# Hand-over from the SSM output stage to the GLU: reload of Z from DRAM, bank release for the last conv down-projection, and tensor-engine warm-up

A Trainium2 kernel in raw Bass, reviewed for correctness before it was run.

## The reference

~~~python
import math
import jax, jax.numpy as jnp
from jax import lax
import numpy as np
D_MODEL = 1024
BATCH = 1
SEQ = 1024
DEPTH = 1
DEC_BATCH = 8
DEC_SEQ = 1
PAST_LEN = 8192
PAGE_SIZE = 128
MIX_WIDTH = D_MODEL
SSM_WIDTH = MIX_WIDTH // 2
CONV_WIDTH = MIX_WIDTH - SSM_WIDTH
SSM_GROUP = 16
N_SSM_GROUPS = SSM_WIDTH // SSM_GROUP
SSM_STATE = 64
CONV_K = 3
CONV_HEADS = 8
D_FF = 2816
IN_PROJ_WIDTH = SSM_WIDTH + 3 * CONV_WIDTH
EPS = 1e-6
DT_MIN = 1e-3
DT_MAX = 1e-1
kernel_name = "hymba_s5_shortconv_macaron_step"
def rmsnorm(x, g):
    xf = x.astype(jnp.float32)
    r = lax.rsqrt(jnp.mean(xf * xf, axis=-1, keepdims=True) + EPS)
    return (xf * r * g.astype(jnp.float32)).astype(x.dtype)
def swiglu(x, w_gate, w_up, w_down):
    return (jax.nn.silu(x @ w_gate) * (x @ w_up)) @ w_down
def s5_discretize(lam_re, lam_im, log_dt, b_re, b_im):
    f32 = jnp.float32
    dt = jnp.exp(log_dt.astype(f32))[:, None]
    lr = lam_re.astype(f32)
    li = lam_im.astype(f32)
    mag = jnp.exp(lr * dt)
    ab_re = mag * jnp.cos(li * dt)
    ab_im = mag * jnp.sin(li * dt)
    den = lr * lr + li * li
    nr = ab_re - 1.0
    ni = ab_im
    coef_re = ((nr * lr + ni * li) / den)[..., None]
    coef_im = ((ni * lr - nr * li) / den)[..., None]
    br = b_re.astype(f32)
    bi = b_im.astype(f32)
    bb_re = coef_re * br - coef_im * bi
    bb_im = coef_re * bi + coef_im * br
    return ab_re, ab_im, bb_re, bb_im
def _complex_affine_combine(e1, e2):
    a1r, a1i, b1r, b1i = e1
    a2r, a2i, b2r, b2i = e2
    return (a1r * a2r - a1i * a2i,
            a1r * a2i + a1i * a2r,
            a2r * b1r - a2i * b1i + b2r,
            a2r * b1i + a2i * b1r + b2i)
def s5_mixer(u, h0_re, h0_im, lam_re, lam_im, log_dt, b_re, b_im, c_re, c_im, d_skip, w_glu, b_glu):
    f32 = jnp.float32
    bsz, seq_len, _ = u.shape
    uf = u.astype(f32)
    ug = uf.reshape(bsz, seq_len, N_SSM_GROUPS, SSM_GROUP)
    ab_re, ab_im, bb_re, bb_im = s5_discretize(lam_re, lam_im, log_dt, b_re, b_im)
    bu_re = jnp.einsum('blgc,gpc->blgp', ug, bb_re)
    bu_im = jnp.einsum('blgc,gpc->blgp', ug, bb_im)
    h0r = h0_re.astype(f32)
    h0i = h0_im.astype(f32)
    bu_re = bu_re.at[:, 0].add(ab_re * h0r - ab_im * h0i)
    bu_im = bu_im.at[:, 0].add(ab_re * h0i + ab_im * h0r)
    a_re = jnp.broadcast_to(ab_re, bu_re.shape)
    a_im = jnp.broadcast_to(ab_im, bu_im.shape)
    _, _, x_re, x_im = lax.associative_scan(_complex_affine_combine, (a_re, a_im, bu_re, bu_im), axis=1)
    y = (jnp.einsum('blgp,gcp->blgc', x_re, c_re.astype(f32))
         - jnp.einsum('blgp,gcp->blgc', x_im, c_im.astype(f32)))
    y = y.reshape(bsz, seq_len, SSM_WIDTH) + d_skip.astype(f32) * uf
    z = jax.nn.gelu(y)
    out = z * jax.nn.sigmoid(z @ w_glu.astype(f32) + b_glu.astype(f32))
    return out.astype(u.dtype), x_re[:, -1], x_im[:, -1]
def short_conv_mixer(x_in, gate_b, gate_c, buf, conv_w):
    seq_len = x_in.shape[1]
    v = gate_c * x_in
    vp = jnp.concatenate([buf.astype(v.dtype), v], axis=1)
    z = conv_w[0] * vp[:, 0:seq_len]
    for k in range(1, CONV_K):
        z = z + conv_w[k] * vp[:, k:k + seq_len]
    return gate_b * z, vp[:, -(CONV_K - 1):]
def decoder_layer(x, h_re, h_im, conv_buf,
                  ffn1_norm, ffn1_w_gate, ffn1_w_up, ffn1_w_down,
                  mix_norm, w_in,
                  ssm_lambda_re, ssm_lambda_im, ssm_log_dt, ssm_b_re, ssm_b_im,
                  ssm_c_re, ssm_c_im, ssm_d, ssm_w_glu, ssm_b_glu,
                  conv_w, w_out,
                  ffn2_norm, ffn2_w_gate, ffn2_w_up, ffn2_w_down):
    h = x + 0.5 * swiglu(rmsnorm(x, ffn1_norm), ffn1_w_gate, ffn1_w_up, ffn1_w_down)
    p = rmsnorm(h, mix_norm) @ w_in
    u = p[..., :SSM_WIDTH]
    x_conv = p[..., SSM_WIDTH:SSM_WIDTH + CONV_WIDTH]
    gate_b = p[..., SSM_WIDTH + CONV_WIDTH:SSM_WIDTH + 2 * CONV_WIDTH]
    gate_c = p[..., SSM_WIDTH + 2 * CONV_WIDTH:]
    s_out, new_re, new_im = s5_mixer(u, h_re, h_im, ssm_lambda_re, ssm_lambda_im, ssm_log_dt,
                                     ssm_b_re, ssm_b_im, ssm_c_re, ssm_c_im, ssm_d, ssm_w_glu, ssm_b_glu)
    c_out, new_buf = short_conv_mixer(x_conv, gate_b, gate_c, conv_buf, conv_w)
    h = h + jnp.concatenate([s_out, c_out.astype(s_out.dtype)], axis=-1) @ w_out
    h = h + 0.5 * swiglu(rmsnorm(h, ffn2_norm), ffn2_w_gate, ffn2_w_up, ffn2_w_down)
    return h, new_re, new_im, new_buf
def setup_inputs(seed: int = 0) -> dict:
    key = jax.random.key(seed)
    ks = jax.random.split(key, 40)
    f32 = jnp.float32
    def nrm(k, shape, scale):
        return scale * jax.random.normal(k, shape, f32)
    n_idx = jnp.arange(SSM_STATE, dtype=f32)
    gp = (DEPTH, N_SSM_GROUPS, SSM_STATE)
    return {
        "x_prompt": nrm(ks[0], (BATCH, SEQ, D_MODEL), 1.0),
        "x_sample": nrm(ks[1], (DEC_BATCH, DEC_SEQ, D_MODEL), 1.0),
        "state_ssm_re": nrm(ks[2], (DEPTH, DEC_BATCH, N_SSM_GROUPS, SSM_STATE), 0.1),
        "state_ssm_im": nrm(ks[3], (DEPTH, DEC_BATCH, N_SSM_GROUPS, SSM_STATE), 0.1),
        "state_conv": nrm(ks[4], (DEPTH, DEC_BATCH, CONV_K - 1, CONV_WIDTH), 1.0),
        "ffn1_norm": 1.0 + nrm(ks[5], (DEPTH, D_MODEL), 0.02),
        "ffn1_w_gate": nrm(ks[6], (DEPTH, D_MODEL, D_FF), D_MODEL ** -0.5),
        "ffn1_w_up": nrm(ks[7], (DEPTH, D_MODEL, D_FF), D_MODEL ** -0.5),
        "ffn1_w_down": nrm(ks[8], (DEPTH, D_FF, D_MODEL), D_FF ** -0.5),
        "mix_norm": 1.0 + nrm(ks[9], (DEPTH, D_MODEL), 0.02),
        "w_in": nrm(ks[10], (DEPTH, D_MODEL, IN_PROJ_WIDTH), D_MODEL ** -0.5),
        "ssm_lambda_re": -0.5 + nrm(ks[11], gp, 0.01),
        "ssm_lambda_im": math.pi * n_idx + nrm(ks[12], gp, 0.01),
        "ssm_log_dt": jax.random.uniform(ks[13], (DEPTH, N_SSM_GROUPS), f32,
                                         minval=math.log(DT_MIN), maxval=math.log(DT_MAX)),
        "ssm_b_re": nrm(ks[14], (DEPTH, N_SSM_GROUPS, SSM_STATE, SSM_GROUP), (2 * SSM_GROUP) ** -0.5),
        "ssm_b_im": nrm(ks[15], (DEPTH, N_SSM_GROUPS, SSM_STATE, SSM_GROUP), (2 * SSM_GROUP) ** -0.5),
        "ssm_c_re": nrm(ks[16], (DEPTH, N_SSM_GROUPS, SSM_GROUP, SSM_STATE), SSM_STATE ** -0.5),
        "ssm_c_im": nrm(ks[17], (DEPTH, N_SSM_GROUPS, SSM_GROUP, SSM_STATE), SSM_STATE ** -0.5),
        "ssm_d": nrm(ks[18], (DEPTH, SSM_WIDTH), 1.0),
        "ssm_w_glu": nrm(ks[19], (DEPTH, SSM_WIDTH, SSM_WIDTH), SSM_WIDTH ** -0.5),
        "ssm_b_glu": nrm(ks[20], (DEPTH, SSM_WIDTH), 0.02),
        "conv_w": nrm(ks[21], (DEPTH, CONV_K, CONV_WIDTH), CONV_K ** -0.5),
        "w_out": nrm(ks[22], (DEPTH, MIX_WIDTH, D_MODEL), MIX_WIDTH ** -0.5),
        "ffn2_norm": 1.0 + nrm(ks[23], (DEPTH, D_MODEL), 0.02),
        "ffn2_w_gate": nrm(ks[24], (DEPTH, D_MODEL, D_FF), D_MODEL ** -0.5),
        "ffn2_w_up": nrm(ks[25], (DEPTH, D_MODEL, D_FF), D_MODEL ** -0.5),
        "ffn2_w_down": nrm(ks[26], (DEPTH, D_FF, D_MODEL), D_FF ** -0.5),
        "final_norm": 1.0 + nrm(ks[27], (D_MODEL,), 0.02),
    }
def reference(x_prompt, x_sample, state_ssm_re, state_ssm_im, state_conv,
              ffn1_norm, ffn1_w_gate, ffn1_w_up, ffn1_w_down,
              mix_norm, w_in,
              ssm_lambda_re, ssm_lambda_im, ssm_log_dt, ssm_b_re, ssm_b_im,
              ssm_c_re, ssm_c_im, ssm_d, ssm_w_glu, ssm_b_glu,
              conv_w, w_out,
              ffn2_norm, ffn2_w_gate, ffn2_w_up, ffn2_w_down,
              final_norm):
    n_prompt = x_prompt.shape[0]
    hp = x_prompt
    hs = x_sample
    p_re, p_im, p_conv, s_re, s_im, s_conv = [], [], [], [], [], []
    for l in range(DEPTH):
        lw = (ffn1_norm[l], ffn1_w_gate[l], ffn1_w_up[l], ffn1_w_down[l],
              mix_norm[l], w_in[l],
              ssm_lambda_re[l], ssm_lambda_im[l], ssm_log_dt[l], ssm_b_re[l], ssm_b_im[l],
              ssm_c_re[l], ssm_c_im[l], ssm_d[l], ssm_w_glu[l], ssm_b_glu[l],
              conv_w[l], w_out[l],
              ffn2_norm[l], ffn2_w_gate[l], ffn2_w_up[l], ffn2_w_down[l])
        zero_h = jnp.zeros((n_prompt, N_SSM_GROUPS, SSM_STATE), jnp.float32)
        zero_buf = jnp.zeros((n_prompt, CONV_K - 1, CONV_WIDTH), x_prompt.dtype)
        hp, r_p, i_p, b_p = decoder_layer(hp, zero_h, zero_h, zero_buf, *lw)
        hs, r_s, i_s, b_s = decoder_layer(hs, state_ssm_re[l], state_ssm_im[l], state_conv[l], *lw)
        p_re.append(r_p); p_im.append(i_p); p_conv.append(b_p)
        s_re.append(r_s); s_im.append(i_s); s_conv.append(b_s)
    y_prompt = rmsnorm(hp, final_norm)
    y_sample = rmsnorm(hs, final_norm)
    new_ssm_re_prompt = jnp.stack(p_re, axis=0)
    new_ssm_im_prompt = jnp.stack(p_im, axis=0)
    new_conv_prompt = jnp.stack(p_conv, axis=0)
    new_ssm_re_sample = jnp.stack(s_re, axis=0)
    new_ssm_im_sample = jnp.stack(s_im, axis=0)
    new_conv_sample = jnp.stack(s_conv, axis=0)
    return (y_prompt, y_sample, new_ssm_re_prompt, new_ssm_im_prompt, new_conv_prompt,
            new_ssm_re_sample, new_ssm_im_sample, new_conv_sample)
_drawn_inputs = setup_inputs
def setup_inputs(seed=0):
    import zlib
    import numpy as np
    out = dict(_drawn_inputs(seed))
    spreads = {}
    factors = {'ffn1_norm': 4.713,
     'ssm_lambda_re': 67.532,
     'ssm_c_re': 13.606,
     'ssm_c_im': 13.796,
     'ssm_b_glu': 171.934,
     'ffn2_norm': 8.0,
     'final_norm': 30.046,
     'ssm_w_glu': 4.26}
    for name, (base, spread) in spreads.items():
        noise = np.random.default_rng([zlib.crc32(name.encode()), seed]).standard_normal(out[name].shape)
        drawn = base * np.exp(spread * noise) if base else spread * noise
        out[name] = __import__('jax').numpy.asarray(drawn.astype(out[name].dtype))
    for name, factor in factors.items():
        out[name] = (out[name] * factor).astype(out[name].dtype)
    return out
~~~

## The kernel before

This version passed the check below.

Parts that the change does not touch are left out, as marked.

~~~python
from contextlib import ExitStack
import numpy as np
import concourse.bass as bass
from concourse import mybir
F32 = mybir.dt.float32
F32R = mybir.dt.float32r
ALU = mybir.AluOpType
ACT = mybir.ActivationFunctionType
P = 128
D = 1024
DC = D // P
SEQ = 1024
DEC = 8
S8 = 8
NK = SEQ // S8
NT = SEQ + DEC
TB = 3
TW = NT // TB
QW = TW // 4
NPAIR = TB * DC // 2
XN = TB * DC
FF = 2816
NF = FF // P
FO = 4
W = 512
WC = W // P
G = 32
GP = G // 2
C16 = 16
NS = 64
EPS = 1e-6
UC = DEC + NK + DEC
XC = DEC + 1 + NK + DEC
YC = DEC + NK
MAGIC = 12582912.0
TWO_PI = 2 * np.pi
PI_A = 6.28125
PI_B = round((TWO_PI - PI_A) * 2**19) / 2**19
PI_C = TWO_PI - PI_A - PI_B
# ... lines 40 to 46 left out
def plan():
# ... lines 48 to 76 left out
    for j in range(4):
        add(("y", j), j % 2)
    add("states", 0)
    add("vout", 1)
    for j in range(WC):
        add(("glu", j), j % 2, True)
    return units, weights
UNITS, WEIGHTS = plan()
FIRST_UP = {"1": WEIGHTS["up1"]}
UP = {"1": WEIGHTS["up1"][1]}
GATE = {"1": WEIGHTS["gate1"][1]}
WEIGHTED = [("u", j) for j in range(WC)]
for _c in range(WC):
    WEIGHTED += [("xc", _c), ("gc", _c), ("gb", _c)]
WEIGHTED += [("glu", j) for j in range(WC)]
DOWN1, DOWNC, DOWNS = 0, FO, FO + WC
TILES = TB * DC
def down_weights(d):
    special = {FO - 1: "last1"}
    return WEIGHTS[special[d]] if isinstance(d, int) and d in special else (2, d)
V_ITEMS = 2 * GP
V_BANKS = [list(range(b, min(b + 3, V_ITEMS))) for b in range(0, V_ITEMS, 3)]
Y_BANKS = [[0, 1, 2], [3, 4, 5], [6, 7]]
PAIRS = ((NF - FO) // 2, NF // 2)
PASSES = (2 * PAIRS[0], 2 * PAIRS[1])
FIRST = (0, PASSES[0])
PAIR0 = (0, PAIRS[0])
LAST_PAIR = (PAIRS[0] - 1, PAIRS[0] + PAIRS[1] - 1)
LAST_PASS = (PASSES[0] - 1, PASSES[0] + PASSES[1] - 1)
A11, A12, A21, A22, S1, S2, S3, S4 = range(8)
B13, B23, B11, B21, B22, T1, T2, T3, T4 = range(9)
PRODUCTS = {"V1a": (A11, B13, "v", True, False), "V1b": (A12, B23, "v", False, True),
# ... lines 109 to 113 left out
SUMS = ["U2", "C11", "U3", "C22", "U4", "C12", "C21"]
ORDER = ["V1a", "V1b", "M1", "M2", "M6", "M5", "M7", "V2a", "M3", "M4", "V2b"]
PLAIN = [(0, 0, "v"), (1, 0, "y"), (0, 1, "x"), (1, 1, "v"), (0, 2, "y"), (1, 2, "x")]
PLAIN_X = [(B13, B23), (B11, B21), (T2, B22)]
PLAIN_ORDER = [(n + i, half) for n in (0, 2, 4) for half in range(2) for i in range(2)]
BLOCKS = [(0, 0), (0, 1), (1, 2), (0, 2), (1, 1), (1, 0)]
UP_PLAIN = [(0, 2, "v"), (0, 0, "x"), (0, 1, "y"), (1, 2, "v"), (1, 0, "x"), (1, 1, "y")]
UP_ORDER = [(n, half) for n in range(6) for half in range(2)]
PLAINS = ((PLAIN, PLAIN_ORDER), (UP_PLAIN, UP_ORDER))
PLAIN_BLOCKS = [block[:2] for block in PLAIN]
UP_BLOCKS = [block[:2] for block in UP_PLAIN]
HI_ORDER = [A11, A12, S1, S2, S3, A21, S4, A22]
PLAIN_HI = [A11, A12, A21, A22]
MADE_ORDER = [S1, S2, S3, S4]
SUMS_AT = [(0, 6), (1, 2), (1, 6), (2, 2), (2, 6)]
OUT_ORDER = [6, 7, 8, 3, 4, 5, 0, 1, 2]
# ... lines 130 to 188 left out
QUARTERS = [n % 3 for n in range(4 * (LAST_PAIR[1] + 1))]
# ... lines 190 to 192 left out
T_MADE = ({T1: 3, T2: 5, T3: 7, T4: 9}, {T1: 10, T2: 11, T3: 12, T4: 13})
XU_ORDER = [T1, T3, T2, T4]
TILE_AFTER = [5 + 38 * n // TILES for n in range(TILES)]
ORDINARY_AFTER = [3 + 34 * n // TILES for n in range(TILES)]
def hybrid_trunk(nc, a, o):
    ctx = ExitStack()
    def sb(name, shape, dt=F32, stack=ctx):
        return stack.enter_context(nc.sbuf_tensor(name, shape, dt))
    def sem(name):
        return ctx.enter_context(nc.semaphore(name))
    def dram(name, shape):
        return nc.dram_tensor(name, shape, F32, kind="Internal").ap()
    with ctx:
        HT = sb("HT", [P, DC, NT])
# ... lines 207 to 212 left out
        XHX = sb("XHX", [P, 3, 4, TW], F32R, st)
        st2 = ExitStack()
        XLX = sb("XLX", [P, 3, 4, TW], F32R, st2)
        st2.close()
        XRX = sb("XRX", [P, 3, 4, TW], F32, st)
        DQH2 = sb("DQH2", [P, 512], F32R, st)
        st.close()
        RAW = sb("RAW", [P, 3, D])
        WH = sb("WH", [P, 3, D], F32R)
        WL = sb("WL", [P, 3, D], F32R)
        IDENT = sb("IDENT", [P, P])
        ONES = sb("ONES", [P, P])
        S = sb("S", [P, NT])
        T = sb("T", [P, NT])
        GAIN = sb("GAIN", [P, 3, DC])
        EPSC = sb("EPSC", [P, 1])
        CW = sb("CW", [P, 3, WC])
        BG = sb("BG", [P, WC])
        CBT = sb("CBT", [P, WC, 2 * DEC])
        VOUT = sb("VOUT", [P, WC, 16])
        SS = sb("SS", [P, S8 + 1, 2])
        RS = sb("RS", [P, S8 + 1])
        RQ = sb("RQ", [QW, 2 * TB, 4])
        LRI = sb("LRI", [P, 3, GP])
        TMP = sb("TMP", [P, 14, GP])
        AP8 = sb("AP8", [P, S8, 3, GP])
        DT = sb("DT", [32, GP])
        DM = sb("DM", [32, C16])
        st = ExitStack()
        XD = sb("XD", [DEC, D], F32, st)
        JUNK = sb("JUNK", [P, D], F32, st)
        st.close()
        WT = sb("WT", [P, GP, 2, P], F32, st)
        st.close()
        HHR = sb("over_HH", [P, 2, NT], F32, st)
# ... lines 248 to 250 left out
        HR = sb("HR", [P, 2, NT], F32, st)
        st.close()
        HH = sb("HH", [P, 2, NT], F32R)
        HL = sb("HL", [P, 2, NT], F32R)
        CB0 = [x[:, 0, 0:8 * P].rearrange("p (n g m) -> p n g m", g=2, m=P) for x in (HHR, HR)]
        st = ExitStack()
        PROD = sb("PROD", [P, 2, GP, C16], F32, st)
        st.close()
        CARR = sb("CARR", [P, 2, P], F32, st)
        CBUF = sb("CBUF", [16, W], F32, st)
# ... lines 261 to 267 left out
        R = sb("R", [P, NT])
        V = R
        st = ExitStack()
        BRAW = sb("BRAW", [P, 2, GP, C16], F32, st)
        PAR = sb("PAR", [96, P], F32, st)
        st.close()
        CS = sb("CS", [P, 2, P], F32, st)
# ... lines 275 to 278 left out
        AST = [sb(f"AST{n}", [P, 512], F32, st) for n in range(2)]
        st.close()
        SQ = sb("SQ", [P, NT])
# ... lines 282 to 284 left out
        CB = sb("CB", [P, GP, 2, 2, P], F32, st)
        Z = sb("Z", [P, 2, 8, YC], F32, st)
        st.close()
        ZH = sb("ZH", [P, WC, NT], F32R, st)
        ZL = sb("ZL", [P, WC, NT], F32R, st)
        st.close()
        sb("over_XH", [P, DC, NT], F32, st)
        LATE = []
# ... lines 293 to 298 left out
        WOH, WOL, WOR = [None] * 3, [None] * 3, [None] * 3
# ... lines 300 to 308 left out
        XHM = sb("XHM", [P, 6, 4, TW], F32R, st)
        st2 = ExitStack()
        XLM = sb("XLM", [P, 6, 4, TW], F32R, st2)
        st2.close()
        XRM = sb("XRM", [P, 6, 4, TW], F32, st)
        st.close()
        XH = sb("XH", [P, DC, NT], F32R)
        XL = sb("XL", [P, DC, NT], F32R)
        st = ExitStack()
        X = sb("X", [P, S8, D], F32, st)
        st.close()
        CA = sb("CA", [P, GP, 2, 9 * C16], F32, st)
        BD = sb("BD", [P, GP, 2, 2 * C16], F32, st)
        st2 = ExitStack()
        CL = sb("CL", [P, 2, 4, P], F32, st2)
        st2.close()
        BS = sb("BS", [P, GP, 2, P], F32, st)
# ... lines 326 to 328 left out
        KT = sb("KT", [32, GP, 15 * C16], F32, st)
        DTM = sb("DTM", [32, GP, C16], F32, st)
        st.close()
        U = sb("U", [P, G, UC], F32, st)
        XS = sb("XS", [P, 2 * GP, XC], F32, st)
        VPRE = sb("VPRE", [P, 2, NK], F32, st)
        DNEW = sb("DNEW", [P, 2, P], F32, st)
        st.close()
        ZT = sb("ZT", [P, WC, NT], F32, st)
        STO = sb("STO", [P, 4, P], F32, st)
        VO = sb("VO", [16, W], F32, st)
        st.close()
        OUT = sb("OUT", [P, 4, D], F32, st)
        st.close()
        UH, UL, UR = [None] * 8, [None] * 8, [None] * 8
# ... lines 344 to 360 left out
        GF = sb("GF", [P, D], F32, st2)
# ... lines 362 to 366 left out
        DQ = [(DQH0, DQL0, DQR0), (DQH1, DQL1, DQR1), (DQH2, DQL2, DQR2), (UH[S2], UL[S2], UR[S2]),
# ... lines 368 to 372 left out
        FIRST_X = {B13: (0, 2), B23: (4, 2), B11: (0, 1), B21: (4, 1), T2: (0, 0), B22: (4, 0)}
        FIRST_T = {T1: 0, T3: 1, T4: 2}
# ... lines 375 to 397 left out
        BANKS = [ctx.enter_context(nc.psum_tensor(f"bank_pair{n}", [P, 1024], F32)) for n in range(3)]
        AB = [[BANKS[0][:, 0:512], BANKS[0][:, 512:1024], BANKS[2][:, 0:512]],
              [BANKS[1][:, 0:512], BANKS[1][:, 512:1024], BANKS[2][:, 512:1024]]]
        DB = [ctx.enter_context(nc.psum_tensor(f"bank_down{b}", [P, 512], F32)) for b in range(2)]
        UD = dram("u_scratch", [W, NT])
        ZD = dram("z_scratch", [W, NT])
        CAD = dram("ca_scratch", [P, GP * 2, 9 * C16])
        BSD = dram("bs_scratch", [P, GP, 2, P])
        BDD = dram("bd_scratch", [P, GP, 2, 2 * C16])
# ... lines 407 to 467 left out
        y_tab = [sem(f"y_tab_{j}") for j in range(WC)]
        z_out = [sem(f"z_out_{j}") for j in range(WC)]
        zt_in = [sem(f"zt_in_{j}") for j in range(WC)]
        z_hi = sem("z_hi")
        z_ready = sem("z_ready")
# ... lines 473 to 501 left out
        block = ctx.enter_context(nc.Block())
        def cols(tb):
            return slice(tb * TW, (tb + 1) * TW)
        def norm_square(k, i):
            if i % 6 < 3:
                return SQ[:, (i % 6) * TW:(i % 6 + 1) * TW]
            return LATE[4 + i % 3][:, :] if k == 1 else S[:, cols(i % 3)]
        BANK = [{"x": AB[g][0], "y": AB[g][1], "v": AB[g][2]} for g in range(2)]
        def block_cols(e, tb):
            return cols(TB - 1 - tb) if e == 0 else cols(tb)
        def gated(e, block):
            return (S, T)[block[0]][:, block_cols(e, block[1])]
        def hidden(e, block):
            return HR[:, block[0], block_cols(e, block[1])]
        def h_block(p, n):
            return gated(ffn_of(p), UP_BLOCKS[n]) if p in PAIR0 else hidden(ffn_of(p), BLOCKS[n])
        def pair_of(k, m):
            return LATE[m % 4][:, :] if k == 1 else T[:, cols(m % 3)]
        def ring(i):
            return (S, T)[i % 6 // 3][:, (i % 3) * TW:(i % 3 + 1) * TW]
        OB = [(AB[0][0], AB[0][1]), (AB[1][0], AB[1][1]), (AB[0][2], AB[1][2])]
        alone = {
            DOWNC + WC - 1: ((AB[0][1], UNITS["states"]), (AB[0][2], UNITS["states"])),
            DOWNS: ((AB[1][1], UNITS[("glu", 1)]), (AB[1][2], UNITS[("glu", 1)])),
            DOWNS + 1: ((AB[0][1], UNITS[("glu", 2)]), (AB[0][2], UNITS[("glu", 2)])),
        }
        alone_order = [0, 1, 2, 3] * 5 + [0, 1, 0, 1]
        def down_bank(d, t):
            if not (isinstance(d, int) and d in alone):
                return DB[t % 2], TILES * d + t - 1
            n = alone_order[t]
            if n in alone_order[:t]:
                last = max(i for i in range(t) if alone_order[i] == n)
                return (DB[n] if n < 2 else alone[d][n - 2][0]), TILES * d + last + 1
            return (DB[n], TILES * d + t - 1) if n < 2 else alone[d][n - 2]
        def x_bank(s):
            if s < 6:
                return AB[1][1 + s % 2], s - 2 if s >= 2 else None
            return AB[1][2], s - 1
        def low_count(k, i):
            return xn_low, XN * k + i + 1
# ... lines 543 to 565 left out
        def z_store(eng, j, t):
            zg = ZD[j * P:(j + 1) * P, :].rearrange("(g c) n -> c g n", c=C16)
            eng.dma_start(zg[:, :, t * NK:(t + 1) * NK],
                          Z[t * C16:(t + 1) * C16, j % 2, :, DEC:YC]).then_inc(z_out[j], 16)
        def down_rows(w, f):
            return w[f * P:(f + 1) * P, :] if isinstance(f, int) else w[bass.ds(f * P, P), :]
        @block.sync
        def _(sp):
# ... lines 574 to 619 left out
            def load_quarter(n):
                p, q = divmod(n, 4)
                e = ffn_of(p)
                if QUARTERS[n] > 2:
                    sp.wait_ge(products, slot_done(LAST_PASS[e], (S2, S1)[QUARTERS[n] - 3]))
                elif n >= 3:
                    sp.wait_ge(pair_full, 6 * (n - 2))
                f = (FO, 0)[e] + 2 * (p - PAIR0[e])
# ... lines 628 to 667 left out
            sp.dma_start(CA[:, :, :, :].rearrange("p g r n -> p (g r) n"), CAD).then_inc(tables_in, 16)
            load(2, DOWNC, down_rows(a["w_out"][0], WC))
            wait_xn(sp, 1)
            for ri, name in enumerate(("state_ssm_re", "state_ssm_im")):
# ... lines 672 to 699 left out
            for c in range(1, WC):
                for what in ("gb",) if c == 1 else ("xc", "gc", "gb"):
                    load_named((what, c))
                load(2, DOWNC + c, down_rows(a["w_out"][0], WC + c))
            load_named(("glu", 0))
            load_named(("glu", 1))
            sp.wait_ge(t0_out, 16 * 16)
            sp.wait_ge(ca_out, 16)
            sp.wait_ge(down_full, last_tile(DOWNC + 2))
            ca_rows = CAD.rearrange("p (g r) n -> p g r n", r=2)
            for ri in range(2):
                for g2 in range(2):
                    half = slice(g2 * NS, (g2 + 1) * NS)
                    sp.dma_start(CB0[ri][half, :, g2, :], ca_rows[half, 0:4, ri, C16:]).then_inc(y_tab[0], 16)
            sp.wait_ge(scanned, 1)
            sp.dma_start(T0FIRST[0], T0D[:, 0:4]).then_inc(y_tab[0], 16)
            gates = UNITS[("gc", 3)]
            sp.wait_ge(banks_free[gates.slot], gates.full(2))
            sp.dma_start(T0FIRST[1], T0D[:, 4:8]).then_inc(y_tab[1], 16)
            last = UNITS[("gb", 3)]
            sp.wait_ge(banks_full[last.slot], last.full(2))
            for j in range(1, WC):
                q = slice(4 * j, 4 * j + 4)
                if j >= 2:
                    sp.dma_start(T0[:, q], T0D[:, q]).then_inc(y_tab[j], 16)
                for g2 in range(2):
                    half = slice(g2 * NS, (g2 + 1) * NS)
                    sp.dma_start(CB[half, q, :, g2, :].rearrange("p g r n -> p (g r) n"),
                                 CAD[half, 8 * j:8 * j + 8, C16:]).then_inc(y_tab[j], 16)
            def load_z(j):
                sp.wait_ge(z_out[j], 16 * 9)
                sp.dma_start(ZT[:, j, :], ZD[j * P:(j + 1) * P, :]).then_inc(zt_in[j], 16)
            for j in range(WC):
                if j == WC - 1:
                    states = UNITS["states"]
                    sp.wait_ge(banks_full[states.slot], states.full(2))
                    load_z(0)
                    load_z(1)
                unit = UNITS[("y", j)]
                sp.wait_ge(banks_free[unit.slot], unit.full(2))
                zg = ZD[j * P:(j + 1) * P, :].rearrange("(g c) n -> c g n", c=C16)
                for t in range(S8 // 2):
                    z_store(sp, j, t)
                with nc.allow_non_contiguous_dma(reason="32 bytes a row, small"):
                    sp.dma_start(zg[:, :, SEQ:NT], Z[0:C16, j % 2, :, 0:DEC]).then_inc(z_out[j], 16)
            load_z(2)
            load_z(3)
            load(2, DOWNS, down_rows(a["w_out"][0], 0))
            for n in range(3):
                sp.dma_start(WOR[n][:, :], down_rows(a["w_out"][0], n + 1)).then_inc(wo_in[n], 16)
            sp.wait_ge(st_out, 2)
            for ri, (ps, ss) in enumerate((("re_prompt", "re_sample"), ("im_prompt", "im_sample"))):
                sp.dma_start(o[ps][0, 0].rearrange("(g e) p -> g (e p)", e=2), STO[0:GP, 2 + ri, :]).then_inc(small_out, 16)
                sp.dma_start(o[ss][0].rearrange("b (g e) p -> (b g) (e p)", e=2), STO[:, ri, :]).then_inc(small_out, 16)
            sp.dma_start(o["conv_sample"][0, :, 1, :], VO[0:DEC, :]).then_inc(small_out, 16)
            sp.dma_start(o["conv_prompt"][0, 0], VO[DEC:DEC + 2, :]).then_inc(small_out, 16)
            for j in range(2, WC):
                load_named(("glu", j))
            for k in PLAIN_HI:
                load_unit(FIRST[1], k)
            sp.wait_ge(small_out, 16 * 7)
            sp.wait_ge(gate_done, TB * WC)
            load_unit(FIRST[1] + 1, A11)
            load_unit(FIRST[1] + 1, A12)
            sp.wait_ge(sums_done, 2 * NPAIR)
# ... lines 765 to 780 left out
        def _(pe):
# ... lines 782 to 789 left out
            def down_tile(d, par, tb, j):
                slot = down_weights(d)[0]
                out, free = down_bank(d, DC * tb + j)
                if isinstance(d, int) and d == 0 and tb == 0 and j < 2:
                    pe.wait_ge(par_free, 3)
                elif isinstance(free, Unit):
                    pe.wait_ge(banks_free[free.slot], free.full(2))
                else:
                    pe.wait_ge(down_free, free)
                out = out[:, 0:TW]
                m = slice(j * P, (j + 1) * P)
                product3(out, WH[:, slot, m], WL[:, slot, m], HH[:, par, cols(tb)], HL[:, par, cols(tb)], True, True
                         ).then_inc(down_full, 1)
            def down_start(d):
# ... lines 804 to 809 left out
            def project(unit, weight, xh=XH, xl=XL, k=DC, x_wait=None, down=None):
# ... lines 811 to 814 left out
                for tb in range(TB):
# ... lines 816 to 821 left out
                    for c in range(k):
                        m = slice(c * P, (c + 1) * P)
                        last = product3(out, WH[:, slot, m], WL[:, slot, m], xh[:, c, cols(tb)],
                                        xl[:, c, cols(tb)], c == 0, c == k - 1)
                        if c == k - 1:
                            last.then_inc(banks_full[unit.slot], 1)
                        if down is not None:
                            down_tile(down[0], down[1], tb, c)
            def project_two(units, weights, k, after):
                for tb in range(TB):
                    for unit in units:
                        bank_wait(unit, tb)
                    for group in (((0, 1),) if k > 0 and tb < TB - 1 else ((0,), (1,))):
# ... lines 835 to 838 left out
                        for c in range(DC):
# ... lines 840 to 842 left out
                            for n in group:
                                slot = weights[n][0]
                                last = product3(AB[units[n].slot][tb][:, 0:TW], WH[:, slot, m], WL[:, slot, m],
                                                XH[:, c, cols(tb)], XL[:, c, cols(tb)], c == 0, c == DC - 1)
                                if c == DC - 1:
                                    last.then_inc(banks_full[units[n].slot], 1)
# ... lines 849 to 877 left out
            pe.wait_ge(const_done, 3)
            def keep_clock(bank, times):
                for n in range(times):
                    pe.transpose(bank[:, (n % 4) * P:(n % 4 + 1) * P], IDENT[:, :], IDENT[:, :])
# ... lines 882 to 906 left out
            def parameters():
# ... lines 908 to 912 left out
                for ri in range(2):
# ... lines 914 to 917 left out
                    last.then_inc(par_full, 1)
            keep_clock(AB[0][0], 20)
            x_next((0, 1), (0,))
            x_next((2,), (1, 2))
# ... lines 922 to 1022 left out
            for n in range(TILES):
# ... lines 1024 to 1029 left out
                if (tb, m) in ((1, 5), (2, 7)):
                    norm_spread(1, tb - 1)
            keep_clock(AB[0][0], 12)
            norm_sums(None, 1, (10, 11))
            keep_clock(AB[0][0], 8)
            project_two((UNITS[("u", 0)], UNITS[("u", 1)]), (WEIGHTS[("u", 0)], WEIGHTS[("u", 1)]), 1,
                        {(0, 1, 4): lambda: norm_spread(1, 2)})
# ... lines 1037 to 1069 left out
            for c in range(WC):
                project(UNITS[("xc", c)], WEIGHTS[("xc", c)])
                project(UNITS[("gc", c)], WEIGHTS[("gc", c)], down=None if c == 0 else (DOWNC + c - 1, (c - 1) % 2))
                project(UNITS[("gb", c)], WEIGHTS[("gb", c)])
                if c == 0:
# ... lines 1075 to 1086 left out
            for j in range(WC):
# ... lines 1088 to 1090 left out
                for b, items in enumerate(Y_BANKS):
# ... lines 1092 to 1101 left out
                    last.then_inc(banks_full[unit.slot], 1)
            unit = UNITS["states"]
            bank_wait(unit, 2)
            for ri in range(2):
# ... lines 1106 to 1114 left out
            last.then_inc(banks_full[unit.slot], 3)
            d = DOWNC + 3
            down_start(d)
            for tb in range(TB):
                down_block(d, d % 2, tb)
            def out_tile2(n, tb, m):
                d = DOWNS + n
                if n == 0:
                    pe.wait_ge(w_split[2], DOWNS + 1)
                pe.wait_ge(wo_ready, 2 * n + 1)
                pe.wait_ge(h_ready, 3 * (DOWNS + 2 * n + 1) + tb + 1)
                out, free = down_bank(d, DC * tb + m)
                if isinstance(free, Unit):
                    pe.wait_ge(banks_free[free.slot], free.full(2))
                else:
                    pe.wait_ge(down_free, free)
                block = slice(m * P, (m + 1) * P)
                pairs = [(WH[:, 2, block], WL[:, 2, block])] if n == 0 else []
                pairs += [(WOH[i][:, block], WOL[i][:, block]) for i in ((0,), (1, 2))[n]]
                for x, (hi, lo) in enumerate(pairs):
                    last = product3(out[:, 0:TW], hi, lo, HH[:, x, cols(tb)], HL[:, x, cols(tb)], x == 0, x == 1)
                last.then_inc(down_full, 1)
            y3 = UNITS[("y", 3)]
            pe.wait_ge(banks_free[y3.slot], y3.full(2))
            keep_clock(AB[y3.slot][2], 12)
            zw = [(z_ready, 4), (z_ready, 8), (z_ready, 12)]
            for j in range(WC):
                if j == WC - 1:
                    for tb in range(TB):
                        for m in range(DC):
                            out_tile2(0, tb, m)
                    pe.wait_ge(down_free, TILES * DOWNS + 20)
                project(UNITS[("glu", j)], WEIGHTS[("glu", j)], ZH, ZL, WC, x_wait=zw if j == 0 else None)
            for tb in range(TB):
                for m in range(DC):
                    out_tile2(1, tb, m)
                    if (tb, m) in SUMS_AT:
                        norm_sums(UNITS[("glu", 3)], 2, (2 * SUMS_AT.index((tb, m)), 2 * SUMS_AT.index((tb, m)) + 1))
                    if (tb, m) in ((1, 5), (2, 7)):
                        norm_spread(2, tb - 1)
            pe.wait_ge(down_free, TILES * (DOWNS + 2))
            pe.wait_ge(banks_free[0], UNITS[("glu", 2)].full(2))
            pe.wait_ge(banks_free[1], UNITS[("glu", 3)].full(2))
            keep_clock(AB[0][0], 12)
            norm_sums(UNITS[("glu", 3)], 2, (10, 11))
            keep_clock(AB[0][0], 8)
            ffn_passes(1)
            p = LAST_PAIR[1]
# ... lines 1163 to 1183 left out
        def _(act):
# ... lines 1185 to 1191 left out
            def h_hi(d, par, tb, wait, reuse=True):
                act.wait_ge(*wait)
                if reuse and not (isinstance(d, int) and d < 2):
                    act.wait_ge(down_full, TILES * (d - 1))
                act.activation(HH[:, par, cols(tb)], T[:, cols(tb)], ACT.Copy).then_inc(hi_done, 1)
            def upper(k, i):
                tb, c = divmod(i, DC)
                act.wait_ge(xn_tmp, XN * k + i + 1)
                act.activation(XH[:, c, cols(tb)], ring(i), ACT.Copy).then_inc(xn_hi, 1)
            def spread(n, columns, src):
                act.wait_ge(spread_full, n + 1)
# ... lines 1203 to 1206 left out
            def unit_hi(t, k):
                e, n = stage(t)
                slot = slot_of(t, k)
                if k in (A11, A12):
# ... lines 1211 to 1214 left out
                    src = UR[slot]
                elif k in (A21, A22):
                    act.wait_ge(a_in[k], 16 * loads_count(t, k))
                    src = AST[k - 2]
# ... lines 1219 to 1224 left out
            def norm(k, d, free_unit):
                def squares(tb, first, last):
                    for c in range(first, last):
# ... lines 1228 to 1232 left out
                        if i >= 6:
                            act.wait_ge(acc_done, NPAIR * (k - 1) + (i - 6) // 2 + 1)
                        act.activation(norm_square(k, i), HT[:, c, cols(tb)], ACT.Square).then_inc(sq_done, 1)
                def root(tb):
                    n = TB * (k - 1) + tb
# ... lines 1238 to 1240 left out
                def spread_block(tb):
                    spread(S8 + 1 + TB * (k - 1) + tb, cols(tb), AB[1][tb][:, 0:TW])
                def uppers(first, last):
                    for i in range(first, last):
# ... lines 1245 to 1288 left out
            def ffn(which, down):
                ug, uu = UNITS["gate" + which], UNITS["up" + which]
                wg, wu = GATE[which], UP[which]
                def silu(f, blocks=range(TB)):
                    for tb in blocks:
# ... lines 1294 to 1296 left out
                        else:
                            take(act, ug, tb)
                            wait_xn(act, 0 if down == 0 else 2)
                        act.activation(S[:, cols(tb)], AB[0][tb][:, 0:TW], ACT.Silu).then_inc(banks_free[0], 1)
                def uppers(f, par):
                    for tb in range(TB):
# ... lines 1303 to 1517 left out
            def evict(unit, tb, dst):
                act.wait_ge(banks_full[unit.slot], unit.full(tb))
                take(act, unit, tb)
                act.activation(dst[:, cols(tb)], AB[unit.slot][tb][:, 0:TW], ACT.Copy).then_inc(banks_free[unit.slot], 1)
            def next_split(name):
                i = WEIGHTED.index(name)
# ... lines 1524 to 1527 left out
            for j in range(WC):
# ... lines 1529 to 1537 left out
                if j == 2:
                    split_hi(2, DOWNC, unit=unit)
                if j > 0:
                    next_split(WEIGHTED[j + 2])
# ... lines 1542 to 1565 left out
            for c in range(WC):
# ... lines 1567 to 1588 left out
                else:
                    act.wait_ge(h_ready, 3 * (DOWNC + c))
                    act.wait_ge(conv_step, 6 * c)
                act.activation(T[:, :], V[:, :], ACT.Copy, scale=CW[:, 2, c:c + 1]).then_inc(conv_in, 1)
                ends = V[:, 6 * NK:SEQ].rearrange("p (s k) -> p s k", k=NK)
                act.activation(VPRE[:, :, 1:NK], ends[:, :, 0:NK - 1], ACT.Copy).then_inc(conv_in, 1)
                if c >= 1:
                    split_hi(2, DOWNC + c, down=DOWNC + c - 1)
                act.activation(VOUT[:, c, 0:DEC], V[:, SEQ:NT], ACT.Copy).then_inc(conv_in, 1)
                act.activation(VOUT[:, c, DEC:DEC + 2], ends[:, :, NK - 1], ACT.Copy).then_inc(conv_in, 1)
# ... lines 1599 to 1609 left out
                for tb in range(TB):
                    h_hi(DOWNC + c, c % 2, tb, (banks_free[unit.slot], unit.full(tb)))
                if c in (0, WC - 1):
                    next_split(WEIGHTED[i + 4])
            for j in range(WC):
                unit = UNITS[("y", j)]
                if j >= 2:
                    act.wait_ge(z_out[j - 2], 16 * 9)
                for b, items in enumerate(Y_BANKS):
                    act.wait_ge(banks_full[unit.slot], unit.full(b))
# ... lines 1620 to 1624 left out
                for t in range(S8 // 2, S8):
                    z_store(act, j, t)
            unit = UNITS["states"]
            act.wait_ge(banks_full[unit.slot], unit.full(2))
            take(act, unit)
            act.activation(STO[:, 0:2, :].rearrange("p r n -> p (r n)"), AB[unit.slot][0][:, 0:2 * P], ACT.Copy)
            act.activation(STO[0:GP, 2:4, :].rearrange("p r n -> p (r n)"), AB[unit.slot][0][0:GP, 2 * P:4 * P], ACT.Copy
                           ).then_inc(banks_free[unit.slot], 3)
            act.wait_ge(banks_free[unit.slot], unit.full(2))
            act.nop().then_inc(st_out, 1)
            unit = UNITS["vout"]
            act.wait_ge(banks_full[unit.slot], unit.full(2))
            take(act, unit)
            act.activation(VO[:, :], AB[unit.slot][0][0:16, :], ACT.Copy).then_inc(banks_free[unit.slot], 3)
            act.wait_ge(banks_free[unit.slot], unit.full(2))
            act.nop().then_inc(st_out, 1)
            y3 = UNITS[("y", 3)]
            for tb in range(TB):
                for j in range(WC):
                    if tb == 0:
                        act.wait_ge(zt_in[j], 16)
                        act.wait_ge(z_out[j], 16 * 9)
                    act.activation(ZH[:, j, cols(tb)], ZT[:, j, cols(tb)], ACT.Copy).then_inc(z_hi, 1)
            split_hi(2, DOWNS, down=DOWNS - 1)
            for j in range(WC):
                unit = UNITS[("glu", j)]
                for tb in range(TB):
                    act.wait_ge(banks_full[unit.slot], unit.full(tb))
                    if j > 0:
                        act.wait_ge(gate_done, 3 * (j - 1) + tb + 1)
                    take(act, unit, tb)
                    act.activation(S[:, cols(tb)], AB[unit.slot][tb][:, 0:TW], ACT.Sigmoid, bias=BG[:, j:j + 1]
                                   ).then_inc(banks_free[unit.slot], 1)
                for tb in range(TB):
                    if j >= 2:
                        act.wait_ge(down_full, TILES * DOWNS + DC * (tb + 1))
                    h_hi(DOWNS + j, j % 2, tb, (gate_done, 3 * j + tb + 1), reuse=j < 2)
                if j < 2:
                    next_split(("glu", j + 2))
                    for n in ((0,), (1, 2))[j]:
# ... lines 1665 to 1718 left out
        def _(dve):
# ... lines 1720 to 1732 left out
            def h_lo(d, par, tb):
                dve.wait_ge(hi_done, 3 * d + tb + 1)
                dve.tensor_tensor(HL[:, par, cols(tb)], T[:, cols(tb)], f(HH[:, par, cols(tb)]), ALU.subtract
                                  ).then_inc(h_ready, 1)
            def add_tile(d, tb, j, scale):
                dve.wait_ge(down_full, TILES * d + DC * tb + j + 1)
                ht = HT[:, j, cols(tb)]
                tile = down_bank(d, DC * tb + j)[0][:, 0:TW]
                if scale == 1.0:
# ... lines 1742 to 1750 left out
            def scaled(k, i):
                tb, c = divmod(i, DC)
                if k < 2 and i >= 6:
                    dve.wait_ge(*low_count(k, i - 6))
                dve.scalar_tensor_tensor(ring(i) if k < 2 else x_raw(i), HT[:, c, cols(tb)], GAIN[:, k, c:c + 1], R[:, cols(tb)], ALU.mult,
                                         ALU.mult).then_inc(xn_tmp, 1)
            def lower(k, i):
                tb, c = divmod(i, DC)
                dve.wait_ge(xn_hi, XN * k + i + 1)
                dve.tensor_tensor(XL[:, c, cols(tb)], ring(i), f(XH[:, c, cols(tb)]), ALU.subtract
                                  ).then_inc(xn_low, 1)
            def normalised(k, tb, after={}, ahead=0):
# ... lines 1763 to 1814 left out
            def ffn(which, down):
                ug, uu = UNITS["gate" + which], UNITS["up" + which]
                wg, wu = GATE[which], UP[which]
                def mul(n, tb):
# ... lines 1819 to 1824 left out
                    else:
                        wait_xn(dve, 0 if down == 0 else 2)
                    dve.tensor_tensor(T[:, cols(tb)], AB[1][tb][:, 0:TW], S[:, cols(tb)], ALU.mult
                                      ).then_inc(banks_free[1], 1)
                def step(n, par):
# ... lines 1830 to 2065 left out
            def x_part(x, part):
                return f(x[:, part[0]:part[0] + 4, cols(part[1])])
            ordinary(0, 4)
            t_step(t_raw(0, T1), x_part(XH, b11), x_part(XL, b11), ALU.add)
# ... lines 2070 to 2113 left out
            for j in range(WC):
                next_lo(WEIGHTED[j + 2])
                if j == 2:
                    split_lo(2, DOWNC)
            unit = UNITS[("tab", 3)]
            dve.wait_ge(banks_free[unit.slot], unit.full(2))
# ... lines 2120 to 2133 left out
            for c in range(WC):
# ... lines 2135 to 2138 left out
                for tb in range(TB):
                    if c > 0:
                        add_block(DOWNC + c - 1, tb, 1.0, WEIGHTS[WEIGHTED[i + 2]] if tb == 1 else None)
                    dve.wait_ge(banks_full[gu.slot], gu.full(tb))
                    dve.wait_ge(banks_free[xu.slot], xu.full(tb))
                    if c > 0:
                        dve.wait_ge(h_ready, 3 * (DOWNC + c - 1) + 3)
                    take(dve, gu, tb)
                    dve.tensor_tensor(V[:, cols(tb)], AB[gu.slot][tb][:, 0:TW], S[:, cols(tb)], ALU.mult
                                      ).then_inc(banks_free[gu.slot], 1)
                    if tb == 0 and c == 0:
# ... lines 2150 to 2162 left out
                if c >= 1:
                    split_lo(2, DOWNC + c)
                tap(T[:, 2 * NK:SEQ], V[:, 0:SEQ - 2 * NK], 0)
                tap(T[:, 0:2 * NK], VPRE[:, :, :].rearrange("p s k -> p (s k)"), 0)
# ... lines 2167 to 2171 left out
                for tb in range(TB):
                    dve.wait_ge(banks_full[bu.slot], bu.full(tb))
                    take(dve, bu, tb)
                    dve.tensor_tensor(T[:, cols(tb)], AB[bu.slot][tb][:, 0:TW], T[:, cols(tb)], ALU.mult
                                      ).then_inc(banks_free[bu.slot], 1)
                    if tb >= 1 and c >= 1:
                        h_lo(DOWNC + c, c % 2, tb - 1)
                for tb in range(TB) if c == 0 else (TB - 1,):
                    h_lo(DOWNC + c, c % 2, tb)
                if c == 0:
                    next_lo(WEIGHTED[i + 4])
            def z_lo(tb, j):
                dve.wait_ge(z_hi, WC * tb + j + 1)
                dve.tensor_tensor(ZL[:, j, cols(tb)], ZT[:, j, cols(tb)], f(ZH[:, j, cols(tb)]), ALU.subtract
                                  ).then_inc(z_ready, 1)
            add_block(DOWNC + 3, 0, 1.0)
            next_lo(("glu", 1))
            add_block(DOWNC + 3, 1, 1.0)
            for j in range(DC):
                add_tile(DOWNC + 3, 2, j, 1.0)
                if j in (5, 6, 7):
                    z_lo(0, j - 5)
# ... lines 2194 to 2197 left out
            for j in range(WC):
                unit = UNITS[("glu", j)]
                for tb in range(TB):
                    dve.wait_ge(banks_free[unit.slot], unit.full(tb))
                    dve.wait_ge(h_ready, 3 * (DOWNS + j - 1) + tb + 1)
                    dve.tensor_tensor(T[:, cols(tb)], S[:, cols(tb)], ZT[:, j, cols(tb)], ALU.mult
                                      ).then_inc(gate_done, 1)
                for tb in range(TB):
# ... lines 2206 to 2268 left out
        def _(pool):
# ... lines 2270 to 2495 left out
            pool.nop().then_inc(scanned, 1)
            pool.wait_ge(down_full, last_tile(DOWNC + 2))
            for ri in range(2):
                for g2 in range(2):
# ... lines 2500 to 2511 left out
_OUTS = [("y_prompt", (1, SEQ, D)), ("y_sample", (DEC, 1, D)), ("re_prompt", (1, 1, G, NS)), ("im_prompt", (1, 1, G, NS)),
         ("conv_prompt", (1, 1, 2, W)), ("re_sample", (1, DEC, G, NS)), ("im_sample", (1, DEC, G, NS)),
         ("conv_sample", (1, DEC, 2, W))]
def kernel(**inputs):
# ... lines 2516 to 2519 left out
    for name, value in inputs.items():
        arrays["in_" + name] = np.ascontiguousarray(value)
        ins[name] = nc.dram_tensor("in_" + name, arrays["in_" + name].shape, F32, kind="ExternalInput").ap()
    for name, shape in _OUTS:
        outs[name] = nc.dram_tensor("out_" + name, shape, F32, kind="ExternalOutput").ap()
# ... lines 2525 to 2528 left out
~~~

## The change

The change shortens the path between the last SSM output unit and the GLU projections. The fourth conv down-projection now borrows two PSUM banks as soon as `("y", 2)` has released them, instead of waiting for the `states` unit to be evicted. All Z stores are issued before the reloads into `ZT`. The last row block is reloaded in three column pieces so that the scalar engine can start splitting its first piece early, and the warm-up transposes before the GLU are dropped.

~~~diff
--- before.py
+++ after.py
@@ -520,9 +520,9 @@
         def ring(i):
             return (S, T)[i % 6 // 3][:, (i % 3) * TW:(i % 3 + 1) * TW]
         OB = [(AB[0][0], AB[0][1]), (AB[1][0], AB[1][1]), (AB[0][2], AB[1][2])]
         alone = {
-            DOWNC + WC - 1: ((AB[0][1], UNITS["states"]), (AB[0][2], UNITS["states"])),
+            DOWNC + WC - 1: ((AB[0][1], UNITS[("y", 2)]), (AB[0][2], UNITS[("y", 2)])),
             DOWNS: ((AB[1][1], UNITS[("glu", 1)]), (AB[1][2], UNITS[("glu", 1)])),
             DOWNS + 1: ((AB[0][1], UNITS[("glu", 2)]), (AB[0][2], UNITS[("glu", 2)])),
         }
         alone_order = [0, 1, 2, 3] * 5 + [0, 1, 0, 1]
@@ -725,26 +725,24 @@
                 for g2 in range(2):
                     half = slice(g2 * NS, (g2 + 1) * NS)
                     sp.dma_start(CB[half, q, :, g2, :].rearrange("p g r n -> p (g r) n"),
                                  CAD[half, 8 * j:8 * j + 8, C16:]).then_inc(y_tab[j], 16)
-            def load_z(j):
-                sp.wait_ge(z_out[j], 16 * 9)
-                sp.dma_start(ZT[:, j, :], ZD[j * P:(j + 1) * P, :]).then_inc(zt_in[j], 16)
             for j in range(WC):
-                if j == WC - 1:
-                    states = UNITS["states"]
-                    sp.wait_ge(banks_full[states.slot], states.full(2))
-                    load_z(0)
-                    load_z(1)
                 unit = UNITS[("y", j)]
                 sp.wait_ge(banks_free[unit.slot], unit.full(2))
                 zg = ZD[j * P:(j + 1) * P, :].rearrange("(g c) n -> c g n", c=C16)
                 for t in range(S8 // 2):
                     z_store(sp, j, t)
                 with nc.allow_non_contiguous_dma(reason="32 bytes a row, small"):
                     sp.dma_start(zg[:, :, SEQ:NT], Z[0:C16, j % 2, :, 0:DEC]).then_inc(z_out[j], 16)
-            load_z(2)
-            load_z(3)
+            states = UNITS["states"]
+            sp.wait_ge(banks_full[states.slot], states.full(2))
+            for j in range(WC - 1):
+                sp.wait_ge(z_out[j], 16 * 9)
+                sp.dma_start(ZT[:, j, :], ZD[j * P:(j + 1) * P, :]).then_inc(zt_in[j], 16)
+            sp.wait_ge(z_out[WC - 1], 16 * 9)
+            for tb in range(TB):
+                sp.dma_start(ZT[:, WC - 1, cols(tb)], ZD[(WC - 1) * P:WC * P, cols(tb)]).then_inc(zt_in[WC - 1], 16)
             load(2, DOWNS, down_rows(a["w_out"][0], 0))
             for n in range(3):
                 sp.dma_start(WOR[n][:, :], down_rows(a["w_out"][0], n + 1)).then_inc(wo_in[n], 16)
             sp.wait_ge(st_out, 2)
@@ -1133,11 +1131,8 @@
                 pairs += [(WOH[i][:, block], WOL[i][:, block]) for i in ((0,), (1, 2))[n]]
                 for x, (hi, lo) in enumerate(pairs):
                     last = product3(out[:, 0:TW], hi, lo, HH[:, x, cols(tb)], HL[:, x, cols(tb)], x == 0, x == 1)
                 last.then_inc(down_full, 1)
-            y3 = UNITS[("y", 3)]
-            pe.wait_ge(banks_free[y3.slot], y3.full(2))
-            keep_clock(AB[y3.slot][2], 12)
             zw = [(z_ready, 4), (z_ready, 8), (z_ready, 12)]
             for j in range(WC):
                 if j == WC - 1:
                     for tb in range(TB):
@@ -1641,10 +1636,13 @@
             y3 = UNITS[("y", 3)]
             for tb in range(TB):
                 for j in range(WC):
                     if tb == 0:
+                        act.wait_ge(z_out[j], 16 * 9)
+                    if j == WC - 1:
+                        act.wait_ge(zt_in[j], 16 * TB if tb > 0 else 16)
+                    elif tb == 0:
                         act.wait_ge(zt_in[j], 16)
-                        act.wait_ge(z_out[j], 16 * 9)
                     act.activation(ZH[:, j, cols(tb)], ZT[:, j, cols(tb)], ACT.Copy).then_inc(z_hi, 1)
             split_hi(2, DOWNS, down=DOWNS - 1)
             for j in range(WC):
                 unit = UNITS[("glu", j)]
~~~

## The check

The check is the build for the chip, then a run in the instruction-level simulator with its race detector on. The run must end, and the outputs must be finite and agree with the reference within bounds. The ways it can end:

A. it passes
B. a data race: two accesses to the same memory (SBUF, PSUM or DRAM) that nothing orders, a PSUM bank conflict among them
C. a semaphore race: a wait that different increments can meet, or an increment or clear that is not ordered with a wait and can change what the wait sees
D. deadlock or hang: instructions wait on each other for ever, whether the build finds the cycle, the simulator stops, or the run times out
E. NaN or inf turns up in an output or on the way
F. wrong values: finite, but they differ from the reference by more than the check allows
G. a read of memory that was never written or still holds another tile's data, or an access out of bounds
H. the build refuses the kernel: no space, an operand or instruction that the hardware rules do not allow, or a check of the builder such as low-precision accumulation
I. the chip stops the program with an error

## The review, before the run

**Semaphore `zt_in[3]` (least trusted).** Before, each `zt_in[j]` received one DMA and the reader waited for 16. Now three DMAs go out back to back: `ZT[:, WC - 1, cols(tb)] ... .then_inc(zt_in[WC - 1], 16)` for `tb` 0, 1, 2. SP waits for nothing between them, so all three are in flight and the total is 48.

The scalar engine waits with `16 * TB if tb > 0 else 16`. The waits for `tb` 1 and 2 ask for 48, the full total, and are sound. The wait for `tb` 0 asks for 16 out of 48.

Any of the three transfers can supply that 16, or a mixture of their per-engine increments can. The Trainium skill's DMA page says that completion is not FIFO per issuing engine, and that two in-flight DMAs sharing one semaphore let an early wait pass before the intended data has landed.

The following `activation(ZH[:, 3, cols(0)], ZT[:, 3, cols(0)])` needs the first transfer in particular. Nothing else orders it: `z_out[3]` covers the stores to DRAM, not the reload. If the simulator finishes the transfers in issue order the numbers come out right. The second and third increments are still unordered with the wait, which a race detector should report as a semaphore race. The visible code otherwise keeps one semaphore per transfer (`zt_in[j]`, `wo_in[n]`) or waits for the group total (`z_out[j]` at 16*9, `small_out` at 16*7).

**PSUM banks of `DOWNC + 3`.** Tiles borrow `AB[0][1]` and `AB[0][2]` once `banks_free[0]` reaches `("y", 2)`'s count. That is the previous unit on slot 0, and `bank_wait(unit, 2)` for `states` comes earlier on PE. The evictions of `states` read only `AB[0][0][:, 0:2*P]` and `[0:GP, 2*P:4*P]`, which is one 512-column bank. PE writing `AB[0][1]` while ACT reads `AB[0][0]` touches two different 2 KiB banks. Safe.

**GLU 0 reusing slot 0.** Its `x_wait` on `z_ready` 4 follows the last `add_tile(DOWNC + 3, ...)` in vector-engine order, so borrowed banks are drained first. Unchanged.

**Removed `y3` wait and `keep_clock`.** `vout` is the next unit on slot 1 after `("y", 3)`, and ACT frees it only after evicting `("y", 3)`. GLU 1's own bank wait therefore covers the removed one. The transposes produced no data that is used.

**`ZT` over `U`.** `ZT` has 4128 floats per partition and `U` has 32*144 = 4608, at the same base. All reloads now follow `sp.wait_ge(banks_full[states.slot], states.full(2))`, which comes after every y matmul on PE. Safe.

**`ZH`/`ZL` over `CB` and `Z`.** ACT still waits for `z_out[j]` at 144 for every `j` during `tb` 0. The stores have therefore left `Z`, and `ZL` ends before `Z` starts in any case. CB's reads finished before ACT evicted the y units.

**`z_out` counts.** SP gives four plus one and ACT gives four, so 9*16 per `j`. Unchanged.

**Deadlock.** SP stores `y` 0 to 3, then waits for `states`. ACT's waits on `z_out[0]` and `z_out[1]` need only stores SP has already issued by then and ACT's own earlier stores. PE reaches `states` without needing any reload. No cycle.

**Shapes.** Each piece is [128, 344] on both sides, contiguous in the last dimension, and the three cover 1032 columns. `ZT[:, 3, :]` is fully written before the waits for 48 pass. No dtype or numeric change.

Chances: A 14%, B 9%, C 71%, D 2%, E 0.5%, F 1.5%, G 1%, H 0.5%, I 0.5%.

Forecast: C.

## The result

The version failed with a semaphore race.

~~~text
SemaphoreRace: Activation (I-16796) waits for semaphore $191 zt_in_3 >= 16, which can be met by SP (I-459) (incremented it to 16) and also by SP (I-461) (incremented it to 48): on hardware the wait may pass after either.
~~~

## The repair

A later version passed the same check. Against the failing version:

~~~diff
--- before.py
+++ after.py
@@ -461,19 +461,20 @@
         carr_in = sem("carr_in")
         cbt_done = sem("cbt_done")
         xs_zero = sem("xs_zero")
         scanned = sem("scanned")
         conv_step = sem("conv_step")
         conv_in = sem("conv_in")
         cb_zero = sem("cb_zero")
         y_tab = [sem(f"y_tab_{j}") for j in range(WC)]
         z_out = [sem(f"z_out_{j}") for j in range(WC)]
-        zt_in = [sem(f"zt_in_{j}") for j in range(WC)]
+        zt_in = [sem(f"zt_in_{j}") for j in range(WC - 1)]
+        zt_last = [sem(f"zt_last_{tb}") for tb in range(TB)]
         z_hi = sem("z_hi")
         z_ready = sem("z_ready")
         small_out = sem("small_out")
         st_out = sem("st_out")
         gf_in = sem("gf_in")
         out_done = sem("out_done")
         y_out = [sem(f"y_out_{n}") for n in range(4)]
         a_in = [sem(f"a_in_{k}") for k in range(4)]
         plain_in = [sem(f"plain_in_{k}") for k in range(2)]
@@ -735,19 +736,19 @@
                 with nc.allow_non_contiguous_dma(reason="32 bytes a row, small"):
                     sp.dma_start(zg[:, :, SEQ:NT], Z[0:C16, j % 2, :, 0:DEC]).then_inc(z_out[j], 16)
             states = UNITS["states"]
             sp.wait_ge(banks_full[states.slot], states.full(2))
             for j in range(WC - 1):
                 sp.wait_ge(z_out[j], 16 * 9)
                 sp.dma_start(ZT[:, j, :], ZD[j * P:(j + 1) * P, :]).then_inc(zt_in[j], 16)
             sp.wait_ge(z_out[WC - 1], 16 * 9)
             for tb in range(TB):
-                sp.dma_start(ZT[:, WC - 1, cols(tb)], ZD[(WC - 1) * P:WC * P, cols(tb)]).then_inc(zt_in[WC - 1], 16)
+                sp.dma_start(ZT[:, WC - 1, cols(tb)], ZD[(WC - 1) * P:WC * P, cols(tb)]).then_inc(zt_last[tb], 16)
             load(2, DOWNS, down_rows(a["w_out"][0], 0))
             for n in range(3):
                 sp.dma_start(WOR[n][:, :], down_rows(a["w_out"][0], n + 1)).then_inc(wo_in[n], 16)
             sp.wait_ge(st_out, 2)
             for ri, (ps, ss) in enumerate((("re_prompt", "re_sample"), ("im_prompt", "im_sample"))):
                 sp.dma_start(o[ps][0, 0].rearrange("(g e) p -> g (e p)", e=2), STO[0:GP, 2 + ri, :]).then_inc(small_out, 16)
                 sp.dma_start(o[ss][0].rearrange("b (g e) p -> (b g) (e p)", e=2), STO[:, ri, :]).then_inc(small_out, 16)
             sp.dma_start(o["conv_sample"][0, :, 1, :], VO[0:DEC, :]).then_inc(small_out, 16)
             sp.dma_start(o["conv_prompt"][0, 0], VO[DEC:DEC + 2, :]).then_inc(small_out, 16)
@@ -1633,19 +1634,19 @@
             act.activation(VO[:, :], AB[unit.slot][0][0:16, :], ACT.Copy).then_inc(banks_free[unit.slot], 3)
             act.wait_ge(banks_free[unit.slot], unit.full(2))
             act.nop().then_inc(st_out, 1)
             y3 = UNITS[("y", 3)]
             for tb in range(TB):
                 for j in range(WC):
                     if tb == 0:
                         act.wait_ge(z_out[j], 16 * 9)
                     if j == WC - 1:
-                        act.wait_ge(zt_in[j], 16 * TB if tb > 0 else 16)
+                        act.wait_ge(zt_last[tb], 16)
                     elif tb == 0:
                         act.wait_ge(zt_in[j], 16)
                     act.activation(ZH[:, j, cols(tb)], ZT[:, j, cols(tb)], ACT.Copy).then_inc(z_hi, 1)
             split_hi(2, DOWNS, down=DOWNS - 1)
             for j in range(WC):
                 unit = UNITS[("glu", j)]
                 for tb in range(TB):
                     act.wait_ge(banks_full[unit.slot], unit.full(tb))
                     if j > 0:
~~~

## Which parts matter

Each of these was run through the same check:

- only the part of the repair at lines 470 to 470 (from `zt_in = [sem(f"zt_in_{j}") for j in range(WC)]`) of the failing version: was refused by the build ("IndexError: list index out of range /   line 2524, in kernel: hybrid_trunk(nc, ins, outs) /   line 573, in hybrid_trunk: @block.sync")
- the repair without its part at lines 744 to 744 (from `sp.dma_start(ZT[:, WC - 1, cols(tb)], ZD[(WC - 1) * P:WC * P, cols(tb)`) of the failing version: was refused by the build ("IndexError: list index out of range /   line 2524, in kernel: hybrid_trunk(nc, ins, outs) /   line 573, in hybrid_trunk: @block.sync")
- the repair without its part at lines 1642 to 1642 (from `act.wait_ge(zt_in[j], 16 * TB if tb > 0 else 16)`) of the failing version: was refused by the build ("IndexError: list index out of range /   line 2524, in kernel: hybrid_trunk(nc, ins, outs) /   line 1179, in hybrid_trunk: @block.scalar")

## Why

**The fault.** Three reloads of the last row block share one semaphore:

`sp.dma_start(ZT[:, WC - 1, cols(tb)], ZD[(WC - 1) * P:WC * P, cols(tb)]).then_inc(zt_in[WC - 1], 16)`

The line runs for `tb` 0, 1 and 2. SP has no wait between the three, so all can be in flight together. The total is 3 * 16 = 48.

The scalar engine reads the count with `act.wait_ge(zt_in[j], 16 * TB if tb > 0 else 16)`. For `tb` 1 and 2 it asks for 48, which needs all three transfers. For `tb` 0 it asks for 16, one transfer's worth out of three.

**How the message comes about.** The wait for 16 is meant for the `tb` 0 piece, because the next instruction copies `ZT[:, j, cols(tb)]` with `j` 3 and `tb` 0. A count says how many increments have arrived, not from which transfer. In the simulated order I-459 raised the semaphore to 16 and I-461 raised it to 48.

Nothing orders I-461 after I-459, nor after the wait. Had I-461 finished first, its 16 would have met the same wait. The tool therefore reports that `zt_in_3 >= 16` "can be met by SP (I-459) ... and also by SP (I-461)". These two fit the first and the third trip of the `tb` loop, since three increments of 16 reach 16, 32 and 48. The message does not name the second transfer.

No other wait closes the gap. `act.wait_ge(z_out[j], 16 * 9)` covers the stores into `ZD`, not the reload out of it.

**The repair.** Three parts act together:
- `zt_last = [sem(f"zt_last_{tb}") for tb in range(TB)]` gives each piece its own semaphore, and `zt_in` shrinks to three entries.
- The reload now increments `zt_last[tb]`.
- The scalar engine waits with `act.wait_ge(zt_last[tb], 16)`.

Each of these semaphores then has one 16-increment transfer in the lines shown, and its wait asks for that full amount. The wait can pass only after the piece about to be read has landed. This cures the ordering and does not merely quiet the checker. It also keeps the early start on the first piece.

**What the runs of parts decide.** All three were refused with an `IndexError`. Once the list has three entries, any line left using `zt_in[3]` fails while the kernel is being built. The runs show that, once the list is shortened, the reload and the wait must both change with it. They say nothing about the race itself, because none reached the simulator.

**What has nothing to do with it.** The earlier bank release in `alone`, the stores moved ahead of the reloads, and the dropped `y3` wait and `keep_clock` all stay in the repaired version, which passes.

**Not settled.** Waiting for 48 at `tb` 0 as well should also remove the ambiguity, at the price of the early start (not run). The failing version's output values are not shown.

## On a chip

Yes, it could do harm: the wait for 16 could pass on increments from the second or third piece, and the scalar engine would then copy bytes of `ZT[:, 3, cols(0)]` that have not landed. The Trainium skill's page "DMA: Bandwidth & Descriptors" says that a DMA's up to 16 engines finish independently, that DMAs from one issuer need not complete in order, and that stale data was seen on trn2 when two in-flight DMAs shared a semaphore. No run on a chip is shown for this kernel.

## The review in hindsight

The review was right in letter and place. The deciding step was to set the total of 48 against each of the waits: "The wait for `tb` 0 asks for 16 out of 48." The review also checked that SP waits for nothing between the three transfers and that `z_out[3]` orders the stores, not the reload.

It also kept the sound waits for 48 apart from the unsound one, and the tool names only the wait for 16. The other suspicions, such as the banks borrowed after `("y", 2)` and the removed `y3` wait, were judged safe, and the repaired version passes with those edits unchanged. No real flaw shows in the argument about `zt_in[3]`.

## What to carry to other kernels

When one DMA is split into pieces so that a reader can start early, give each piece its own semaphore and wait for that piece's full increment, or have every wait ask for the total of all pieces in flight. For each wait on a DMA semaphore, add up every increment that may have been issued by that moment, earlier ones included: where nothing is waited for between the transfers, a smaller threshold does not say which transfer landed. Issue order on one engine does not repair this, since the Trainium skill's DMA page says completion is not FIFO per issuing engine.
